# A change to a kernel

A Trainium2 kernel in raw Bass. Each change is traced through the code before it is run; then its result is given, and at the end why.

## The inputs

From the reference program:

~~~python
D_MODEL = 1024
BATCH = 1
SEQ = 1024
DEPTH = 2
DEC_BATCH = 1
DEC_SEQ = 64
PAST_LEN = 128
CHUNK = 64
D_CONV = D_MODEL
CONV_W = 3
RET_HEADS = 4
RET_DK = D_MODEL // 8
RET_DV = D_MODEL // 4
D_QK = RET_HEADS * RET_DK
D_RV = RET_HEADS * RET_DV
IN_SIZES = (D_CONV, D_CONV, D_CONV, D_CONV, D_QK, D_QK, D_RV, D_RV, D_MODEL, D_MODEL)
D_IN = sum(IN_SIZES)
ROPE_BASE = 10000.0
EPS = 1e-6
kernel_name = "gated_shortconv_retention_stream_step"
_drawn_inputs = setup_inputs
def setup_inputs(seed: int = 0) -> dict:
    key = jax.random.key(seed)
    ks = jax.random.split(key, 12)
    f32 = jnp.float32
    x_prompt = jax.random.normal(ks[0], (BATCH, SEQ, D_MODEL), f32)
    x_sample = jax.random.normal(ks[1], (DEC_BATCH, DEC_SEQ, D_MODEL), f32)
    state_conv = jax.random.normal(ks[2], (DEPTH, DEC_BATCH, CONV_W - 1, D_CONV), f32)
    state_ret = 0.5 * jax.random.normal(ks[3], (DEPTH, DEC_BATCH, RET_HEADS, RET_DK, RET_DV), f32)
    norm_g = 1.0 + 0.02 * jax.random.normal(ks[4], (DEPTH, D_MODEL), f32)
    w_in = jax.random.normal(ks[5], (DEPTH, D_MODEL, D_IN), f32) * D_MODEL ** -0.5
    conv_w = jax.random.normal(ks[6], (DEPTH, CONV_W, D_CONV), f32) * CONV_W ** -0.5
    w_a = jax.random.normal(ks[7], (DEPTH, D_CONV, D_MODEL), f32) * D_CONV ** -0.5
    w_r = jax.random.normal(ks[8], (DEPTH, D_RV, D_MODEL), f32) * D_RV ** -0.5
    w_o = jax.random.normal(ks[9], (DEPTH, D_MODEL, D_MODEL), f32) * D_MODEL ** -0.5
    final_g = 1.0 + 0.02 * jax.random.normal(ks[10], (D_MODEL,), f32)
    return {"x_prompt": x_prompt, "x_sample": x_sample, "state_conv": state_conv,
            "state_ret": state_ret, "norm_g": norm_g, "w_in": w_in, "conv_w": conv_w,
            "w_a": w_a, "w_r": w_r, "w_o": w_o, "final_g": final_g}
def setup_inputs(seed=0):
    import zlib
    import numpy as np
    out = dict(_drawn_inputs(seed))
    spreads = {}
    factors = {}
    for name, (base, spread) in spreads.items():
        noise = np.random.default_rng([zlib.crc32(name.encode()), seed]).standard_normal(out[name].shape)
        drawn = base * np.exp(spread * noise) if base else spread * noise
        out[name] = __import__('jax').numpy.asarray(drawn.astype(out[name].dtype))
    for name, factor in factors.items():
        out[name] = (out[name] * factor).astype(out[name].dtype)
    return out
~~~

## The kernel

This version passes the check below. Parts that the changes do not touch are left out, as marked.

~~~python
import concourse.bass as bass
from concourse import mybir
from contextlib import ExitStack
F32 = mybir.dt.float32
F32R = mybir.dt.float32r
ALU = mybir.AluOpType
ACT = mybir.ActivationFunctionType
ds = bass.ds
P = 128
D = 1024
KT = D // P
SEQ, DEC, PAST = 1024, 64, 128
LAYERS = 2
HEADS, DK, DV = 4, 128, 256
CHUNK = 128
NCH = SEQ // CHUNK
GAP = SEQ
SAMP = SEQ + 2
TAIL = SAMP + DEC
COLS = TAIL + 2
BANK = 512
THIRD = COLS // 3
EPS = 1e-6
OPEN = 1
HC, B_, C_, ZA, Q_, K_, V_, ZR, GA, GR = 0, 1024, 2048, 3072, 4096, 4608, 5120, 6144, 7168, 8192
WL = 96
UL = 120
BL = 52
# ... lines 29 to 31 left out
NHC = 134
PG, PW, PF, PS = 0, 16, 64, 72
NPAR = 104
def build(nc, x_prompt, x_sample, state_conv, state_ret, norm_g, w_in, conv_w, w_a, w_r, w_o, final_g,
          rope_c, head_c, ident_c, y_prompt, y_sample, conv_p, ret_p, conv_s, ret_s, x_keep):
    with ExitStack() as ctx:
# ... lines 38 to 40 left out
        def place(name, shape, dtype, offset=None):
            n = 4
            for s in shape[1:]:
                n *= s
            if dtype == mybir.dt.bfloat16:
                n //= 2
            if offset is None:
                offset = at[0]
                at[0] += (n + 31) // 32 * 32
            return nc.alloc_sbuf_tensor_at(name, shape, dtype, offset=base + offset), (offset + n + 31) // 32 * 32
# ... lines 51 to 67 stand in the diff
        kT, _ = place("kT", [P, COLS], F32, offset=e)
        S, e = place("S", [P, NCH + 2, DV], F32, offset=e)
        V, e = place("V", [P, NCH + 1, DV], F32, offset=e)
        K, e = place("K", [P, NCH + 1, DK], F32, offset=e)
        Pr, e = place("Pr", [P, NCH + 1, CHUNK], F32, offset=e)
        zs, e = place("zs", [P, 2, COLS], F32, offset=e)
        rope, e = place("rope", [P, 2, COLS], F32, offset=e)
        junk = []
        for c in range(4):
            t, e2 = place(f"junk{c}", [P, DV], mybir.dt.bfloat16, offset=e if c < 3 else None)
            junk.append(t)
            e = e2 if c < 3 else e
        assert e <= area + 2 * KT * TILE
        w_raw = [place(f"w_raw{s}", [P, D], F32)[0] for s in range(2)]
        w_hi = [place(f"w_hi{s}", [P, D], F32R)[0] for s in range(2)]
        w_lo = [place(f"w_lo{s}", [P, D], F32R)[0] for s in range(2)]
        T0, _ = place("T0", [P, COLS], F32)
        t1_at = at[0]
        U, _ = place("U", [P, COLS + 4], F32)
        par_rows, _ = place("par_rows", [P, P], F32, offset=t1_at + 64)
        T1 = U[:, 2:2 + COLS]
        ident, _ = place("ident", [P, P + 2], F32)
        ones, _ = place("ones", [P, P], F32)
        par, _ = place("par", [P, NPAR], F32)
        hc, _ = place("hc", [P, NHC], F32)
        conv_keep, _ = place("conv_keep", [P, 2, 2, KT], F32)
        sums, _ = place("sums", [P, 9], F32)
        means, _ = place("means", [P, 9], F32)
        power, _ = place("power", [P, 9], F32)
        rstds, _ = place("rstds", [P, 9], F32)
        neg_half, _ = place("neg_half", [P, 9], F32)
        zero, _ = place("zero", [P, 1], F32)
        assert at[0] <= nc.sbuf_usable_end - base, (at[0], nc.sbuf_usable_end - base)
        I = ident[:, 2:2 + P]
        ps = ctx.enter_context(nc.psum_tensor("ps", [P, 8, BANK], F32))
        psf = ps[:, :, :].rearrange("p b n -> p (b n)")
        def slot(s):
            return ps[:, 3 * s:3 * s + 3, 0:THIRD]
        def cols(a):
            return a.rearrange("p (c n) -> p c n", c=3)
        small = psf[:, 6 * BANK:8 * BANK]
        small_k = small.rearrange("p (c n) -> p c n", n=CHUNK)
        small_v = small.rearrange("p (c n) -> p c n", n=DV)
        k_s = ps[0:DEC, 6, 0:DK]
        v_s = ps[0:DEC, 6, DK:DK + DV]
        score_s = ps[0:DEC, 7, 0:DEC]
        o_s = ps[:, 6, 0:2 * DEC].rearrange("p (v n) -> p v n", v=2)
# ... lines 115 to 120 stand in the diff
        gaps_set = sem("gaps_set")
# ... lines 122 to 127 stand in the diff
        weights_hi = sem("weights_hi")
        weights_split = sem("weights_split")
        weights_started = sem("weights_started")
        unit_done = sem("unit_done")
# ... lines 132 to 134 left out
        ssq_cleared = sem("ssq_cleared")
        squared = sem("squared")
        ssq_added = sem("ssq_added")
        norm_summed = sem("norm_summed")
        mean_ready = sem("mean_ready")
        norm_power = sem("norm_power")
        diag_ready = sem("diag_ready")
        rstd_spread = sem("rstd_spread")
        rstd_copied = sem("rstd_copied")
        normed = sem("normed")
# ... lines 145 to 152 left out
        swapped = sem("swapped")
        swapped_sin = sem("swapped_sin")
        roped = sem("roped")
# ... lines 156 to 176 left out
        a_split = sem("a_split")
        merged = sem("merged")
        m_hi_ready = sem("m_hi_ready")
# ... lines 180 to 186 stand in the diff
        def head_bases(l, h):
            if isinstance(h, int) and h == 0:
                return l * WL, l * (UL // 2), l * BL
            return l * WL + h * 8 - 2, l * (UL // 2) + h * 7 - 4, l * BL + h * 13 - 3
        B_KT, B_SC, B_V0, B_V1, B_X, B_KVA, B_KVB, B_S, B_OA, B_OB = range(10)
# ... lines 192 to 197 stand in the diff
            def load(n, s, src, shape_k, first=False):
                if not first:
                    sp.wait_ge(weights_split, n - 1)
                sp.dma_start(w_raw[s][:, :].rearrange("p (k n) -> p k n", k=shape_k), src).then_inc(weights_loaded[s], 16)
# ... lines 202 to 205 left out
            def loads_head(l, h, j0=0):
                wb, _, _ = head_bases(l, h)
# ... lines 208 to 217 left out
            for l in range(LAYERS):
                if l == 0:
                    sp.wait_ge(x_cols_act, 5)
                    sp.wait_ge(x_cols_dve, 4)
                    for g in range(4):
                        sp.dma_start(x_keep[:, 2 * g:2 * g + 2, :], x[:, 2 * g:2 * g + 2, :]).then_inc(x_stored, 16)
                sp.wait_ge(x_stored, 64 * (l + 1))
                sp.wait_ge(h_ready, KT * (l + 1))
                sp.dma_start(rope[:, :, :], rope_c.rearrange("a p n -> p a n")).then_inc(rope_loaded, 16)
                loads_head(l, 0, j0=2)
                with sp.Fori(1, HEADS) as h:
# ... lines 229 to 233 left out
                with sp.Fori(1, KT // 2) as i:
                    for j in range(2):
                        load(l * WL + W_GR + i * 2 + j, j, w_in_at(l, GR + i * (2 * P) + j * P), KT)
                with sp.Fori(0, KT) as m:
                    for j, part in enumerate((HC, C_, B_, ZA)):
                        load(l * WL + W_A + m * 4 + j, j % 2, w_in_at(l, part + m * P), KT)
                with sp.Fori(0, KT) as m:
                    sp.wait_ge(weights_split, l * WL + W_AG + m * 2)
                    load(0, 0, w_in_at(l, GA + m * P), KT, first=True)
                    load(0, 1, w_a[l, :, ds(m * P, P)].rearrange("(k p) n -> p k n", p=P), KT, first=True)
                for j in range(2):
                    load(l * WL + W_O + j, j, w_o[l, :, j * P:(j + 1) * P].rearrange("(k p) n -> p k n", p=P), KT)
# ... lines 246 to 251 stand in the diff
                        sp.dma_start(conv_p[l, 0, row].rearrange("(k p) -> p k", p=P), conv_keep[:, 0, row, :]).then_inc(conv_stored, 16)
                        sp.dma_start(conv_s[l, 0, row].rearrange("(k p) -> p k", p=P), conv_keep[:, 1, row, :]).then_inc(conv_stored, 16)
                with sp.Fori(1, KT // 2) as i:
                    for j in range(2):
                        load(l * WL + W_O + i * 2 + j, j, w_o[l, :, ds(i * (2 * P) + j * P, P)].rearrange("(k p) n -> p k n", p=P), KT)
                if l < LAYERS - 1:
                    for j, col in enumerate((K_, Q_)):
                        load((l + 1) * WL + j, j, w_in_at(l + 1, col), KT)
                    for g in range(4):
                        sp.wait_ge(slot_read[0], l * (UL // 2) + U_O // 2 + g + 1 + OPEN)
                        sp.wait_ge(slot_read[1], l * (UL // 2) + U_O // 2 + g + 1 + OPEN)
                        sp.dma_start(x_keep[:, 2 * g:2 * g + 2, :], x[:, 2 * g:2 * g + 2, :]).then_inc(x_stored, 16)
# ... lines 264 to 274 stand in the diff
        def _(pool):
            nc.gpsimd.memset(ones[:, :], 1.0).then_inc(ones_set, 1)
            nc.gpsimd.memset(neg_half[:, :], -0.5).then_inc(ones_set, 1)
            nc.gpsimd.memset(zero[:, :], 0.0).then_inc(ones_set, 1)
            pool.wait_ge(ones_set, 3)
            def split(n, n2, s, units_before=None):
# ... lines 281 to 285 left out
                nc.gpsimd.tensor_tensor(w_hi[s][:, :], w_raw[s][:, :], zero[:, 0:1].to_broadcast([P, D]), ALU.add).then_inc(weights_hi, 1)
# ... lines 287 to 289 left out
            def norm_rstd(k):
                pool.wait_ge(mean_ready, k + 1)
                nc.gpsimd.tensor_tensor(power[:, :], means[:, :], neg_half[:, :], ALU.pow).then_inc(norm_power, 1)
            def o_pow(i, rows, c0, n):
                pool.wait_ge(o_mean, i + 1)
                nc.gpsimd.tensor_tensor(power[0:rows, c0:c0 + n], means[0:rows, c0:c0 + n],
                                        neg_half[0:rows, c0:c0 + n], ALU.pow).then_inc(o_power, 1)
            def head(l, h):
                wb, _, _ = head_bases(l, h)
# ... lines 299 to 304 left out
                split(wb + last, w2 + last // 2, 0)
                o_pow(n3, DEC, 8, 1)
                o_pow(n3 + 1, P, 0, 4)
# ... lines 308 to 315 stand in the diff
                split(l * WL + W_GR - 1, l * (WL // 2) + W_GR // 2 - 1, 1)
                with pool.Fori(W_GR // 2, WL // 2) as i:
                    for j in range(2):
                        split(l * WL + i * 2 + j, l * (WL // 2) + i, j)
            norm_rstd(LAYERS)
# ... lines 321 to 346 stand in the diff
                nc.scalar.activation(rstd_row[:, :], rstd_cols, ACT.Copy).then_inc(rstd_copied, 1)
            def output_high(b):
                act.wait_ge(small_read, b + 1 + OPEN)
                nc.scalar.activation(o_hi[:, :, SAMP:TAIL], T1s, ACT.Copy).then_inc(o_hi_ready, 1)
                for v in range(2):
                    act.wait_ge(small_read, b + v + 2 + OPEN)
                    nc.scalar.activation(o_hi[:, v, 0:SEQ], T1[:, 0:SEQ], ACT.Copy).then_inc(o_hi_ready, 1)
            def head(l, h):
                _, u2, bb = head_bases(l, h)
                first = isinstance(h, int)
                n = l * HEADS + h
                b0 = bb if first else bb + 3
                uv = 2 if first else 10
                def unit(j):
                    act.wait_ge(unit_done, u2 * 2 + j + 1 + OPEN)
                def batch(b):
                    act.wait_ge(small_done, b + 1)
                act.wait_ge(small_read, bb + OPEN)
                act.dma_start(hc[:, :], head_c[ds(h, 1)].rearrange("a p n -> (a p) n")).then_inc(head_loaded, 16)
                act.wait_ge(states_stored, n * 32 + OPEN)
                act.dma_start(S[:, NCH + 1, :], state_ret[ds(l, 1), 0, ds(h, 1)].rearrange("a b p n -> (a b p) n")).then_inc(state_loaded, 16)
# ... lines 368 to 375 stand in the diff
                swap(1, 1.0)
                batch(b0 + B_KT)
                act.wait_ge(head_loaded, n * 16 + 16)
                nc.scalar.activation(K[:, 0:NCH, :], small_k, ACT.Identity, scale=hc[:, KDEC:KDEC + 1]).then_inc(small_read, 1)
                for v, t in enumerate((T0[:, :], T1)):
                    unit(uv + v)
                    if v == 0:
                        act.wait_ge(roped, n * 2 + 2 + OPEN)
                    else:
                        act.wait_ge(o_split, n * 3 + OPEN)
                    nc.scalar.activation(cols(t), slot(v), ACT.Copy).then_inc(slot_read[v], 1)
                    batch(b0 + B_V0 + v)
                    nc.scalar.activation(V[:, 0:NCH, v * P:(v + 1) * P], small_k, ACT.Copy).then_inc(small_read, 1)
                batch(b0 + B_X)
                nc.scalar.activation(K[0:DEC, NCH, :], k_s, ACT.Identity, scale=hc[0:DEC, KDECS:KDECS + 1])
                nc.scalar.activation(V[0:DEC, NCH, :], v_s, ACT.Copy).then_inc(sample_copied, 1)
                unit(uv + 2)
                nc.scalar.activation(cols(zs[:, 0, :]), slot(0), ACT.Sigmoid).then_inc(z_gate, 1)
                batch(b0 + B_S)
                nc.scalar.activation(junk[0][0:DEC, :], small_v[0:DEC, 2, :], ACT.Square, accum_out=sums[0:DEC, 8:9]).then_inc(o_squared, 1)
                for g in range(2):
                    batch(b0 + B_OA + g)
                    for c in range(4):
                        i = nc.scalar.activation(junk[c][:, :], small_v[:, c, :], ACT.Square, accum_out=sums[:, 4 * g + c:4 * g + c + 1])
                    i.then_inc(o_squared, 1)
                    if g == 0:
                        unit(uv + 3)
                        nc.scalar.activation(cols(zs[:, 1, :]), slot(1), ACT.Sigmoid).then_inc(z_gate, 1)
# ... lines 404 to 406 left out
            with act.Fori(0, LAYERS) as l:
                copy_rstd(l)
                for m in range(KT):
                    act.wait_ge(normed, l * KT + m + 1)
                    nc.scalar.activation(act_hi[:, m, :], (T0[:, :], T1)[m % 2], ACT.Copy).then_inc(h_hi_ready, 1)
# ... lines 412 to 417 left out
                for j in range(2):
                    act.wait_ge(unit_done, l * UL + U_GR - 8 + j + 1 + OPEN)
                    act.wait_ge(o_split, (l * HEADS + HEADS) * 3 + OPEN)
                    nc.scalar.activation(cols((T0[:, :], T1)[j]), slot(j), ACT.Sigmoid).then_inc(slot_read[j], 1)
                with act.Fori(1, KT // 2) as i:
                    for j in range(2):
                        act.wait_ge(unit_done, l * UL + U_GR + i * 2 + j + 1 + OPEN)
                        act.wait_ge(r_gated, l * KT + i * 2 + j + OPEN)
                        nc.scalar.activation(cols((T0[:, :], T1)[j]), slot(j), ACT.Sigmoid).then_inc(slot_read[j], 1)
                act.wait_ge(r_gated, l * KT + KT + OPEN)
                act.wait_ge(states_stored, (l + 1) * (32 * HEADS) + OPEN)
                with act.Fori(0, KT) as m:
# ... lines 430 to 433 left out
                    nc.scalar.activation(cols(T0[:, :]), slot(0), ACT.Copy).then_inc(slot_read[0], 1)
                    act.wait_ge(u_ready, t + 1)
                    nc.scalar.activation(T0[:, :], T1, ACT.Identity, scale=par[:, ds(l * 24 + m + (PW + 16), 1)]).then_inc(conv_first, 1)
                    act.wait_ge(unit_done, u2 * 2 + 4 + OPEN)
                    act.wait_ge(conv_third, t + 1)
                    nc.scalar.activation(cols(T1), slot(1), ACT.Sigmoid).then_inc(a_gate, 1)
                    act.wait_ge(a_product, t + 1)
                    nc.scalar.activation(prod_hi[:, ds(m, 1), :].rearrange("p a n -> p (a n)"), T0[:, :], ACT.Copy).then_inc(a_hi_ready, 1)
                act.wait_ge(a_split, l * KT + KT + OPEN)
                def gate_a(l, m):
                    act.wait_ge(unit_done, l * UL + U_AG + m * 2 + 1 + OPEN)
                    act.wait_ge(merged, l * KT + m + OPEN)
                    nc.scalar.activation(cols(T0[:, :]), slot(0), ACT.Sigmoid).then_inc(slot_read[0], 1)
                with act.Fori(0, KT - 1) as m:
                    gate_a(l, m)
                gate_a(l, KT - 1)
                for m in range(KT):
                    act.wait_ge(merged, l * KT + m + 1 + OPEN)
                    nc.scalar.activation(act_hi[:, m, :], r[:, m, :], ACT.Copy).then_inc(m_hi_ready, 1)
# ... lines 453 to 466 stand in the diff
            for free in (small_read, slot_read[0], slot_read[1], roped, ssq_added, r_gated, a_split, merged, o_split):
                dve.sem_inc(free, OPEN)
            V_.memset(x[:, :, GAP:SAMP], 0.0).then_inc(gaps_set, 1)
            V_.memset(x[:, :, TAIL:COLS], 0.0).then_inc(gaps_set, 1)
            V_.memset(means[:, :], 1.0).then_inc(gaps_set, 1)
            for c in range(1, NCH + 1, 2):
# ... lines 473 to 492 stand in the diff
            def gated_output(hn, b):
                dve.wait_ge(small_done, b + 1)
                V_.tensor_tensor(T1s, o_s, zs[:, :, SAMP:TAIL], ALU.mult).then_inc(small_read, 1)
                dve.wait_ge(o_hi_ready, hn * 3 + 1)
                V_.tensor_tensor(o_lo[:, :, SAMP:TAIL], T1s, o_hi[:, :, SAMP:TAIL].bitcast(F32), ALU.subtract).then_inc(o_split, 1)
                for v in range(2):
                    dve.wait_ge(small_done, b + v + 2)
                    dve.wait_ge(o_split, hn * 3 + v + 1 + OPEN)
                    V_.tensor_tensor(T1[:, 0:SEQ], small, zs[:, v, 0:SEQ], ALU.mult).then_inc(small_read, 1)
                    dve.wait_ge(o_hi_ready, hn * 3 + v + 2)
                    V_.tensor_tensor(o_lo[:, v, 0:SEQ], T1[:, 0:SEQ], o_hi[:, v, 0:SEQ].bitcast(F32), ALU.subtract).then_inc(o_split, 1)
            def head(l, h):
                _, u2, bb = head_bases(l, h)
                first = isinstance(h, int)
                n = l * HEADS + h
                b0 = bb if first else bb + 3
                uv = 2 if first else 10
                def unit(j):
                    dve.wait_ge(unit_done, u2 * 2 + j + 1 + OPEN)
                def batch(b):
# ... lines 513 to 522 stand in the diff
                    V_.tensor_tensor(cols(r[:, w, :]), slot(w % 2), cols(r[:, w, :]), ALU.add).then_inc(slot_read[w % 2], 1)
                def scan(c, last):
                    if c == 0:
                        i = V_.tensor_copy(S[:, 0, :], small_v[:, 0, :])
                    else:
                        i = V_.scalar_tensor_tensor(S[:, c, :], S[:, c - 1, :], hc[:, G128:G128 + 1], small_v[:, c % 4, :], ALU.mult, ALU.add)
                    i.then_inc(small_read if last else scanned, 1)
                def normalise(k, rows, c0, nch, src):
                    dve.wait_ge(o_squared, n * 3 + k + 1)
                    V_.tensor_scalar(means[0:rows, c0:c0 + nch], sums[0:rows, c0:c0 + nch], hc[0:rows, OA_:OA_ + 1], EPS, ALU.mult, ALU.add).then_inc(o_mean, 1)
                    dve.wait_ge(o_power, n * 3 + k + 1)
                    V_.tensor_scalar(rstds[0:rows, c0:c0 + nch], power[0:rows, c0:c0 + nch], hc[0:rows, OB_:OB_ + 1], None, ALU.mult).then_inc(o_rstd, 1)
                    dve.wait_ge(o_rstd, n * 3 + k + 1)
                    V_.tensor_tensor(V[0:rows, c0:c0 + nch, :], src, rstds[0:rows, c0:c0 + nch, None].to_broadcast([rows, nch, DV]), ALU.mult).then_inc(small_read, 1)
                dve.wait_ge(rope_loaded, l * 16 + 16)
                if not first:
                    dve.wait_ge(slot_read[1], u2 + OPEN)
                    gated_output(n - 1, bb)
# ... lines 541 to 547 left out
                V_.tensor_tensor(Pr[:, 0:NCH, :], small_k, hc[:, None, MASK:MASK + CHUNK].to_broadcast([P, NCH, CHUNK]), ALU.mult).then_inc(small_read, 1)
                batch(b0 + B_X)
                dve.wait_ge(sample_copied, n + 1)
                V_.tensor_tensor(Pr[0:DEC, NCH, 0:DEC], score_s, hc[0:DEC, MASK:MASK + DEC], ALU.mult).then_inc(small_read, 1)
                def silu(v):
                    unit(uv + 2 + v)
                    dve.wait_ge(z_gate, n * 2 + v + 1)
                    V_.tensor_tensor(cols(zs[:, v, :]), slot(v), cols(zs[:, v, :]), ALU.mult).then_inc(slot_read[v], 1)
# ... lines 556 to 569 left out
                V_.scalar_tensor_tensor(S[:, NCH, :], S[:, NCH + 1, :], hc[:, G64:G64 + 1], small_v[:, 0, :], ALU.mult, ALU.add).then_inc(sample_state, 1)
# ... lines 571 to 576 left out
            with dve.Fori(0, LAYERS) as l:
                norm_scale(l)
                dve.wait_ge(rstd_copied, l + 1)
                def normal_tile(m):
                    V_.scalar_tensor_tensor((T0[:, :], T1)[m % 2], x[:, m, :], par[:, ds(l * KT + m + PG, 1)], rstd_row[:, :], ALU.mult, ALU.mult).then_inc(normed, 1)
                normal_tile(0)
                for m in range(KT):
# ... lines 584 to 588 left out
                    V_.tensor_tensor(act_lo[:, m, :], (T0[:, :], T1)[m % 2], act_hi[:, m, :].bitcast(F32), ALU.subtract).then_inc(h_ready, 1)
                V_.memset(r[:, :, :], 0.0).then_inc(r_cleared, 1)
                dve.wait_ge(x_stored, l * 64 + 64)
                for half in (o_hi, o_lo):
                    V_.memset(half[:, :, GAP:SAMP].bitcast(F32), 0.0)
                    V_.memset(half[:, :, TAIL:COLS].bitcast(F32), 0.0).then_inc(r_cleared, 1)
# ... lines 595 to 599 left out
                for w in range(KT):
                    dve.wait_ge(unit_done, l * UL + U_GR - 6 + w + 1 + OPEN)
                    V_.tensor_tensor(cols(r[:, w, :]), slot(w % 2), cols(r[:, w, :]), ALU.add).then_inc(slot_read[w % 2], 1)
                for j in range(2):
                    dve.wait_ge(slot_read[j], l * (UL // 2) + (U_GR - 8) // 2 + 5 + OPEN)
                    V_.tensor_tensor(r[:, j, :], r[:, j, :], (T0[:, :], T1)[j], ALU.mult).then_inc(r_gated, 1)
                with dve.Fori(1, KT // 2) as i:
                    for j in range(2):
                        dve.wait_ge(slot_read[j], l * (UL // 2) + U_GR // 2 + i + 1 + OPEN)
                        rm = r[:, ds(i * 2 + j, 1), :].rearrange("p a n -> p (a n)")
                        V_.tensor_tensor(rm, rm, (T0[:, :], T1)[j], ALU.mult).then_inc(r_gated, 1)
                with dve.Fori(0, KT) as m:
# ... lines 612 to 615 left out
                    V_.tensor_tensor(cols(T1), slot(1), cols(T0[:, :]), ALU.mult).then_inc(slot_read[1], 1)
# ... lines 617 to 619 left out
                    V_.tensor_copy(conv_keep[:, 1, :, ds(m, 1)].rearrange("p r a -> p (r a)"), T1[:, TAIL - 2:TAIL]).then_inc(conv_kept, 1)
                    V_.tensor_copy(T1[:, GAP:GAP + 1], par[:, ds(l * 16 + m + PS, 1)])
                    V_.tensor_copy(T1[:, GAP + 1:GAP + 2], par[:, ds(l * 16 + m + (PS + 8), 1)]).then_inc(u_ready, 1)
                    dve.wait_ge(conv_first, t + 1)
                    V_.scalar_tensor_tensor(T0[:, :], U[:, 1:1 + COLS], par[:, ds(l * 24 + m + (PW + 8), 1)], T0[:, :], ALU.mult, ALU.add).then_inc(conv_second, 1)
                    dve.wait_ge(conv_second, t + 1)
                    V_.scalar_tensor_tensor(T0[:, :], U[:, 0:COLS], par[:, ds(l * 24 + m + PW, 1)], T0[:, :], ALU.mult, ALU.add).then_inc(conv_third, 1)
                    dve.wait_ge(unit_done, u2 * 2 + 3 + OPEN)
                    dve.wait_ge(conv_third, t + 1)
                    V_.tensor_tensor(cols(T0[:, :]), slot(0), cols(T0[:, :]), ALU.mult).then_inc(slot_read[0], 1)
                    dve.wait_ge(a_gate, t + 1)
                    dve.wait_ge(slot_read[0], u2 + 2 + OPEN)
                    V_.tensor_tensor(cols(T0[:, :]), slot(1), cols(T0[:, :]), ALU.mult).then_inc(slot_read[1], 1)
                    dve.wait_ge(slot_read[1], u2 + 2 + OPEN)
                    V_.tensor_tensor(T0[:, :], T0[:, :], T1, ALU.mult).then_inc(a_product, 1)
                    dve.wait_ge(a_hi_ready, t + 1)
                    V_.tensor_tensor(prod_lo[:, ds(m, 1), :].rearrange("p a n -> p (a n)"), T0[:, :],
                                     prod_hi[:, ds(m, 1), :].rearrange("p a n -> p (a n)").bitcast(F32), ALU.subtract).then_inc(a_split, 1)
                def merge(l, m, rm):
# ... lines 639 to 641 left out
                    V_.tensor_tensor(cols(T1), slot(1), cols(T0[:, :]), ALU.mult).then_inc(slot_read[1], 1)
                    dve.wait_ge(slot_read[1], u2 + 1 + OPEN)
                    V_.tensor_tensor(rm, rm, T1, ALU.add).then_inc(merged, 1)
# ... lines 645 to 647 left out
                with dve.Fori(0, KT - 1) as m:
                    merge(l, m, r[:, ds(m, 1), :].rearrange("p a n -> p (a n)"))
                for m in range(KT - 1):
                    merged_low(m)
# ... lines 652 to 676 stand in the diff
                    pe.wait_ge((x_cols_act, x_cols_dve)[c % 2], c // 2)
                _, n = chunk_cols(c)
                src = x_rows[:, c, :] if c < NCH else T0[0:DEC, 0:D]
                for k in range(KT):
# ... lines 681 to 694 stand in the diff
            def tile_products(s, ws, hi, lo, k, ktiles, a):
                terms = ((w_hi[ws], hi), (w_hi[ws], lo), (w_lo[ws], hi))
                done = []
                for t, (w, b) in enumerate(terms):
                    for c in range(3):
                        done.append(mm(ps[:, 3 * s + c, 0:THIRD], w[:, a:a + P], b[:, k, c * THIRD:(c + 1) * THIRD],
                                       start=(k == 0 and t == 0), stop=(k == ktiles - 1 and t == 2)))
                return done
            def unit(n, u2, s, hi=act_hi, lo=act_lo, between={}, ready=None):
                pe.wait_ge(weights_split, n + 1)
                pe.wait_ge(slot_read[s], u2 + OPEN)
                for k in range(KT):
                    if k in between:
                        between[k]()
                    if ready is not None:
                        ready(k)
                    done = tile_products(s, s, hi, lo, k, KT, k * P)
                    if k == 0:
                        done[0].then_inc(weights_started, 1)
                done[-1].then_inc(unit_done, 1)
            def first_units(l):
                for s in range(2):
                    pe.wait_ge(weights_split, l * WL + s + 1)
                    pe.wait_ge(rstd_copied, l + 1)
# ... lines 719 to 738 left out
            def turn_output_sample(b):
                pe.wait_ge(small_read, b + OPEN)
                for v in range(2):
                    i = mm(o_s[:, v, :], V[0:DEC, NCH, v * P:(v + 1) * P], I[0:DEC, 0:DEC], start=True, stop=True)
                i.then_inc(small_done, 1)
            def turn_output(v, b):
                pe.wait_ge(small_read, b + OPEN)
                for c in range(NCH):
# ... lines 747 to 753 stand in the diff
                first = isinstance(h, int)
                n = l * HEADS + h
                b0 = bb if first else bb + 3
                n1, u1 = (n0 + 2, u2 + 1) if first else (n0 + 4, u2 + 5)
                def turn_keys():
                    pe.wait_ge(small_read, b0 + B_KT + OPEN)
                    pe.wait_ge(roped, n * 2 + 1 + OPEN)
                    for c in range(NCH):
                        i = nc.tensor.transpose(small_k[:, c, :], kT[:, c * CHUNK:(c + 1) * CHUNK], I)
                    i.then_inc(small_done, 1)
                def scores():
                    pe.wait_ge(small_read, b0 + B_SC + OPEN)
                    pe.wait_ge(roped, n * 2 + 2 + OPEN)
                    for c in range(NCH):
                        a = c * CHUNK
                        i = mm(small_k[:, c, :], kT[:, a:a + CHUNK], qT[:, a:a + CHUNK], start=True, stop=True)
                    i.then_inc(small_done, 1)
                def turn_values(v):
                    pe.wait_ge(small_read, b0 + B_V0 + v + OPEN)
                    pe.wait_ge(slot_read[v], u1 + 1 + OPEN)
                    for c in range(NCH):
                        i = nc.tensor.transpose(small_k[:, c, :], (T0[:, :], T1)[v][:, c * CHUNK:(c + 1) * CHUNK], I)
                    i.then_inc(small_done, 1)
                def sample_batch():
                    pe.wait_ge(small_read, b0 + B_X + OPEN)
                    mm(score_s, kT[:, SAMP:TAIL], qT[:, SAMP:TAIL], start=True, stop=True)
                    nc.tensor.transpose(k_s, kT[:, SAMP:TAIL], I)
                    for v, src in enumerate((T0[:, :], T1)):
                        i = nc.tensor.transpose(v_s[:, v * P:(v + 1) * P], src[:, SAMP:TAIL], I)
                    i.then_inc(small_done, 1)
                def keys_by_values(g):
                    pe.wait_ge(small_read, b0 + B_KVA + g + OPEN)
                    for c in range(4):
                        i = mm(small_v[:, c, :], K[:, 4 * g + c, :], V[:, 4 * g + c, :], start=True, stop=True)
                    i.then_inc(small_done, 1)
                def sample_output():
                    pe.wait_ge(small_read, b0 + B_S + OPEN)
                    pe.wait_ge(state_loaded, n * 16 + 16)
                    mm(small_v[:, 0, :], K[0:DEC, NCH, :], V[0:DEC, NCH, :], start=True, stop=True)
                    mm(small_v[0:DEC, 2, :], Pr[0:DEC, NCH, 0:DEC], V[0:DEC, NCH, :], start=True, stop=False)
                    mm(small_v[0:DEC, 2, :], qT[:, SAMP:TAIL], S[:, NCH + 1, :], start=False, stop=True).then_inc(small_done, 1)
                def outputs(g):
                    pe.wait_ge(small_read, b0 + B_OA + g + OPEN)
                    for c in range(4 * g, 4 * g + 4):
                        i = mm(small_v[:, c % 4, :], Pr[:, c, :], V[:, c, :], start=True, stop=c == 0)
                        if c:
                            i = mm(small_v[:, c % 4, :], qT[:, c * CHUNK:(c + 1) * CHUNK], S[:, c - 1, :], start=False, stop=True)
                    i.then_inc(small_done, 1)
                if first:
                    first_units(l)
                else:
                    unit(n0, u2, 0, between=output_batches(bb))
                    unit(n0 + 1, u2, 1)
                    for w in range(KT):
                        w_r_unit(n0 + 2, u2 + 1, w, n * 3)
# ... lines 809 to 818 stand in the diff
                for j in range(2):
                    unit(l * WL + W_GR - 2 + j, l * (UL // 2) + (U_GR - 8) // 2, j,
                         between=output_batches(l * BL + BL - 3) if j == 0 else {})
                for w in range(KT):
                    w_r_unit(l * WL + W_GR, l * (UL // 2) + (U_GR - 6) // 2, w, (l * HEADS + HEADS) * 3)
                with pe.Fori(1, KT // 2) as i:
                    for j in range(2):
                        unit(l * WL + W_GR + i * 2 + j, l * (UL // 2) + U_GR // 2 + i, j)
                with pe.Fori(0, KT) as m:
                    for j in range(4):
                        unit(l * WL + W_A + m * 4 + j, l * (UL // 2) + U_A // 2 + m * 2 + j // 2, j % 2)
                with pe.Fori(0, KT) as m:
                    unit(l * WL + W_AG + m * 2, l * (UL // 2) + U_AG // 2 + m, 0)
                    pe.wait_ge(a_split, l * KT + KT + OPEN)
                    unit(l * WL + W_AG + m * 2 + 1, l * (UL // 2) + U_AG // 2 + m, 1, prod_hi, prod_lo)
                for j in range(2):
                    unit(l * WL + W_O + j, l * (UL // 2) + U_O // 2, j,
                         ready=(lambda k: pe.wait_ge(m_split, l * KT + k + 1)) if j == 0 else None)
# ... lines 837 to 851 stand in the diff
         (LAYERS, 1, 2, D), (LAYERS, 1, HEADS, DK, DV)]
def shape_constants(np):
    half = DK // 2
    pos = np.zeros(COLS, np.float32)
    pos[0:SEQ] = np.arange(SEQ)
    pos[SAMP:TAIL] = PAST + np.arange(DEC)
    inv = (1.0 / (10000.0 ** (np.arange(half, dtype=np.float32) / half))).astype(np.float32)
    ang = (inv[:, None] * pos[None, :]).astype(np.float32).astype(np.float64)
    rope = np.zeros((2, P, COLS), np.float32)
    rope[0, 0:half] = rope[0, half:] = np.cos(ang)
    rope[1, 0:half] = -np.sin(ang)
    rope[1, half:] = np.sin(ang)
    heads = np.zeros((HEADS, P, NHC), np.float32)
    i = np.arange(CHUNK, dtype=np.float64)
    for h in range(HEADS):
# ... lines 867 to 869 left out
        heads[h, 0:DEC, KDECS] = g ** (DEC - 1 - i[0:DEC])
# ... lines 871 to 873 left out
        heads[h, :, G64] = g ** DEC
    ident = np.zeros((P, P + 2), np.float32)
    ident[:, 2:] = np.eye(P, dtype=np.float32)
    return {"rope_c": rope, "head_c": heads, "ident_c": ident}
# ... lines 878 to 897 left out
~~~

## The check

Each version is built for the chip and then run in the instruction-level simulator with its race detector on. The run must end, and the outputs must be finite and agree with the reference within bounds. A version can fail by a data race, a semaphore race, a deadlock, NaN or inf, wrong values, a read of memory that it has not written, or a refusal by the build. The simulator fills memory that was never written with NaN and refuses most reads of bytes that still belong to an earlier tile.

## Change 1, to the kernel above

~~~diff
--- before.py
+++ after.py
@@ -51,17 +51,18 @@
         TILE = COLS * 4
         act_hi, _ = place("act_hi", [P, KT, COLS], F32R)
         act_lo, _ = place("act_lo", [P, KT, COLS], F32R)
-        y_rows, _ = place("y_rows", [P, 2, D], F32, offset=0)
+        y_rows, _ = place("y_rows", [P, NCH + 1, D], F32, offset=0)
+        row_squares, _ = place("row_squares", [P, NCH + 1, D], mybir.dt.bfloat16, offset=0)
         r_at = at[0]
         r, _ = place("r", [P, KT, COLS], F32)
         x_rows, _ = place("x_rows", [P, NCH, D], F32, offset=r_at)
-        yT, _ = place("yT", [P, KT, COLS], F32, offset=r_at)
         area = at[0]
         at[0] += 2 * KT * TILE
         x, _ = place("x", [P, KT, COLS], F32, offset=area)
         prod_hi, e = place("prod_hi", [P, KT, COLS], F32R, offset=area)
         prod_lo, _ = place("prod_lo", [P, KT, COLS], F32R, offset=e)
         rstd_row, _ = place("rstd_row", [P, COLS], F32, offset=area + KT * TILE)
+        g_rows, _ = place("g_rows", [P, D], F32, offset=area + KT * TILE)
         o_hi, e = place("o_hi", [P, 2, COLS], F32R, offset=area)
         o_lo, e = place("o_lo", [P, 2, COLS], F32R, offset=e)
         qT, e = place("qT", [P, COLS], F32, offset=e)
@@ -115,6 +116,7 @@
         T1s = T1[:, 0:2 * DEC].rearrange("p (v n) -> p v n", v=2)
         def sem(name):
             return ctx.enter_context(nc.semaphore(name))
+        ident_loaded = sem("ident_loaded")
         consts_loaded = sem("consts_loaded")
         ones_set = sem("ones_set")
         rows_loaded = [sem(f"rows_loaded{c}") for c in range(NCH + 1)]
@@ -122,6 +124,8 @@
         params_turned = sem("params_turned")
         params_ready = sem("params_ready")
         rows_turned = sem("rows_turned")
+        rows_squared = sem("rows_squared")
+        u_cleared = sem("u_cleared")
         x_cols_act = sem("x_cols_act")
         x_cols_dve = sem("x_cols_dve")
         weights_loaded = [sem(f"weights_loaded{s}") for s in range(2)]
@@ -180,7 +184,8 @@
         m_split = sem("m_split")
         y_turned = sem("y_turned")
         y_read = sem("y_read")
-        y_stored = [sem(f"y_stored{s}") for s in range(2)]
+        y_stored = sem("y_stored")
+        g_loaded = sem("g_loaded")
         block = ctx.enter_context(nc.Block())
         def chunk_cols(c):
             return (c * CHUNK, CHUNK) if c < NCH else (SAMP, DEC)
@@ -192,6 +197,7 @@
         @block.sync
         def _(sp):
             sp.sem_inc(conv_stored, OPEN)
+            sp.dma_start(ident[:, :], ident_c).then_inc(ident_loaded, 16)
             for c in range(NCH):
                 sp.dma_start(x_rows[:, c, :], x_prompt[0, c * P:(c + 1) * P, :]).then_inc(rows_loaded[c], 16)
             sp.dma_start(T0[0:DEC, 0:D], x_sample[0]).then_inc(rows_loaded[NCH], 16)
@@ -246,6 +252,8 @@
                 sp.wait_ge(unit_done, l * UL + U_O + OPEN)
                 for g in range(4):
                     sp.dma_start(x[:, 2 * g:2 * g + 2, :], x_keep[:, 2 * g:2 * g + 2, :]).then_inc(x_loaded[g], 16)
+                if l == LAYERS - 1:
+                    sp.dma_start(g_rows[:, :], final_g.rearrange("(a n) -> a n", a=1).to_broadcast([P, D])).then_inc(g_loaded, 16)
                 sp.wait_ge(conv_kept, KT * (l + 1))
                 with nc.allow_non_contiguous_dma(reason="two rows of 1024 from feature-major columns"):
                     for row in range(2):
@@ -264,11 +272,10 @@
             for c in range(NCH + 1):
                 sp.wait_ge(y_read, c + 1)
                 if c < NCH:
-                    sp.dma_start(y_prompt[0, c * P:(c + 1) * P, :], y_rows[:, c % 2, :]).then_inc(y_stored[c % 2], 16)
+                    sp.dma_start(y_prompt[0, c * P:(c + 1) * P, :], y_rows[:, c, :]).then_inc(y_stored, 16)
                 else:
-                    sp.dma_start(y_sample[0], y_rows[0:DEC, c % 2, :]).then_inc(y_stored[c % 2], 16)
-            sp.wait_ge(y_stored[0], 16 * (NCH // 2 + 1))
-            sp.wait_ge(y_stored[1], 16 * (NCH // 2))
+                    sp.dma_start(y_sample[0], y_rows[0:DEC, c, :]).then_inc(y_stored, 16)
+            sp.wait_ge(y_stored, 16 * (NCH + 1))
             sp.wait_ge(conv_stored, 64 * LAYERS + OPEN)
             sp.wait_ge(states_stored, 32 * HEADS * LAYERS + OPEN)
         @block.gpsimd
@@ -308,8 +315,8 @@
                 o_pow(n3 + 2, P, 4, 4)
             with pool.Fori(0, LAYERS) as l:
                 split(l * WL, l * (WL // 2), 0)
+                norm_rstd(l)
                 split(l * WL + 1, l * (WL // 2), 1, l * UL)
-                norm_rstd(l)
                 head(l, 0)
                 with pool.Fori(1, HEADS) as h:
                     head(l, h)
@@ -321,26 +328,25 @@
         @block.scalar
         def _(act):
             act.sem_inc(states_stored, OPEN)
-            act.dma_start(ident[:, :], ident_c).then_inc(consts_loaded, 16)
             act.dma_start(par_rows[PG:PG + 16, :], norm_g.rearrange("l (k p) -> (l k) p", p=P)).then_inc(consts_loaded, 16)
             act.dma_start(par_rows[PW:PW + 48, :], conv_w.rearrange("l w (k p) -> (l w k) p", p=P)).then_inc(consts_loaded, 16)
             act.dma_start(par_rows[PF:PF + 8, :], final_g.rearrange("(k p) -> k p", p=P)).then_inc(consts_loaded, 16)
             act.dma_start(par_rows[PS:PS + 32, :], state_conv.rearrange("l b r (k p) -> (l b r k) p", p=P)).then_inc(consts_loaded, 16)
+            for c in range(NCH + 1):
+                act.wait_ge(rows_loaded[c], 16)
+                _, n = chunk_cols(c)
+                src = x_rows[:, c, :] if c < NCH else T0[0:DEC, 0:D]
+                nc.scalar.activation(row_squares[0:n, c, :], src, ACT.Square, accum_out=sums[0:n, c:c + 1]).then_inc(rows_squared, 1)
+                if c % 2 == 0:
+                    act.wait_ge(rows_turned, c + 1)
+                    a, n = chunk_cols(c)
+                    nc.scalar.activation(x[:, :, a:a + n], psf[:, 0:KT * n].rearrange("p (k n) -> p k n", k=KT),
+                                         ACT.Copy).then_inc(x_cols_act, 1)
             act.wait_ge(params_turned, 1)
             nc.scalar.activation(par[:, :], ps[:, 6, 0:NPAR], ACT.Copy).then_inc(params_ready, 1)
-            for c in range(0, NCH + 1, 2):
-                act.wait_ge(rows_turned, c + 1)
-                a, n = chunk_cols(c)
-                nc.scalar.activation(x[:, :, a:a + n], psf[:, 0:KT * n].rearrange("p (k n) -> p k n", k=KT),
-                                     ACT.Copy).then_inc(x_cols_act, 1)
             def square(k8, m):
                 act.wait_ge(ssq_added, k8 + m + OPEN)
                 nc.scalar.activation(T0[:, :], x[:, ds(m, 1), :].rearrange("p a n -> p (a n)"), ACT.Square).then_inc(squared, 1)
-            act.wait_ge(x_cols_act, 5)
-            act.wait_ge(x_cols_dve, 4)
-            act.wait_ge(gaps_set, 2)
-            with act.Fori(0, KT) as m:
-                square(0, m)
             rstd_cols = psf[:, 3 * BANK:3 * BANK + COLS]
             def copy_rstd(k):
                 act.wait_ge(rstd_spread, k + 1)
@@ -368,8 +374,7 @@
                 def swap(j, scale):
                     unit(j)
                     act.wait_ge(roped, n * 2 + j + OPEN)
-                    nc.scalar.activation(T0[0:64, :].rearrange("p (c n) -> p c n", c=3), slot(j)[64:128], ACT.Copy, scale=scale)
-                    nc.scalar.activation(T0[64:128, :].rearrange("p (c n) -> p c n", c=3), slot(j)[0:64], ACT.Copy, scale=scale).then_inc(swapped, 1)
+                    nc.scalar.activation(cols(T0[0:64, :]), slot(j)[64:128], ACT.Copy, scale=scale).then_inc(swapped, 1)
                 if not first:
                     output_high(bb)
                 swap(0, DK ** -0.5)
@@ -453,14 +458,7 @@
                 with act.Fori(0, KT // 2) as i:
                     for j in range(2):
                         act.wait_ge(slot_read[j], l * (UL // 2) + U_O // 2 + i + 1 + OPEN)
-                        square(l * KT + KT, i * 2 + j)
-            copy_rstd(LAYERS)
-            for c in range(0, NCH + 1, 1):
-                act.wait_ge(y_turned, c + 1)
-                if c >= 2:
-                    act.wait_ge(y_stored[c % 2], 16 * (c // 2))
-                rows = P if c < NCH else DEC
-                nc.scalar.activation(y_rows[0:rows, c % 2, :], psf[0:rows, 3 * BANK * (c % 2):3 * BANK * (c % 2) + D], ACT.Copy).then_inc(y_read, 1)
+                        square(l * KT, i * 2 + j)
         @block.vector
         def _(dve):
             V_ = nc.vector
@@ -473,20 +471,22 @@
                 dve.wait_ge(rows_turned, c + 1)
                 a, n = chunk_cols(c)
                 V_.tensor_copy(x[:, :, a:a + n], psf[:, 3 * BANK:3 * BANK + KT * n].rearrange("p (k n) -> p k n", k=KT)).then_inc(x_cols_dve, 1)
+            dve.wait_ge(rows_squared, NCH + 1)
+            V_.tensor_scalar(means[:, 0:NCH], sums[:, 0:NCH], 1.0 / D, EPS, ALU.mult, ALU.add)
+            V_.tensor_scalar(means[0:DEC, 8:9], sums[0:DEC, 8:9], 1.0 / D, EPS, ALU.mult, ALU.add).then_inc(mean_ready, 1)
             dve.wait_ge(params_ready, 1)
-            V_.memset(U[:, :], 0.0).then_inc(ssq_cleared, 1)
-            def add_squares(k, m):
-                dve.wait_ge(squared, k * KT + m + 1)
-                dve.wait_ge(ssq_added, k * KT + m + OPEN)
+            V_.memset(U[:, 0:2], 0.0).then_inc(u_cleared, 1)
+            dve.wait_ge(rows_turned, NCH + 1)
+            def add_squares(l, m):
+                dve.wait_ge(squared, l * KT + m + 1)
+                dve.wait_ge(ssq_added, l * KT + m + OPEN)
                 V_.tensor_tensor(T1, T1, T0[:, :], ALU.add).then_inc(ssq_added, 1)
-            dve.wait_ge(ssq_cleared, 1)
-            with dve.Fori(0, KT) as m:
-                add_squares(0, m)
-            def norm_scale(k):
-                dve.wait_ge(norm_summed, k + 1)
-                V_.tensor_scalar(means[:, 0:NCH], ps[:, 3, 0:NCH], 1.0 / D, EPS, ALU.mult, ALU.add)
-                V_.tensor_scalar(means[0:DEC, 8:9], ps[0:DEC, 3, 8:9], 1.0 / D, EPS, ALU.mult, ALU.add).then_inc(mean_ready, 1)
-                dve.wait_ge(norm_power, k + 1)
+            def norm_means(l):
+                dve.wait_ge(norm_summed, l + 1)
+                V_.tensor_scalar(means[:, 0:NCH], ps[:, 6, 0:NCH], 1.0 / D, EPS, ALU.mult, ALU.add)
+                V_.tensor_scalar(means[0:DEC, 8:9], ps[0:DEC, 6, 8:9], 1.0 / D, EPS, ALU.mult, ALU.add).then_inc(mean_ready, 1)
+            def norm_scale(l):
+                dve.wait_ge(norm_power, l + 1)
                 V_.tensor_tensor(T0[:, 0:SEQ].rearrange("p (c n) -> p c n", n=P), I[:, None, :].to_broadcast([P, NCH, P]),
                                  power[:, 0:NCH, None].to_broadcast([P, NCH, P]), ALU.mult)
                 V_.tensor_scalar(T0[0:DEC, GAP:COLS], ident[0:DEC, 0:DEC + 4], power[0:DEC, 8:9], None, ALU.mult).then_inc(diag_ready, 1)
@@ -513,10 +513,12 @@
                     dve.wait_ge(small_done, b + 1)
                 def rotate(j, out, scale):
                     unit(j)
+                    V_.tensor_scalar(cols(T0[64:128, :]), slot(j)[0:64], scale, None, ALU.mult)
                     dve.wait_ge(swapped, n * 2 + j + 1)
-                    V_.tensor_tensor(T0[:, :], T0[:, :], rope[:, 1, :], ALU.mult).then_inc(swapped_sin, 1)
                     V_.scalar_tensor_tensor(cols(out[:, :]), slot(j), scale, cols(rope[:, 0, :]), ALU.mult, ALU.mult).then_inc(slot_read[j], 1)
                     dve.wait_ge(slot_read[j], u2 + 1 + OPEN)
+                    V_.tensor_tensor(T0[:, :], T0[:, :], rope[:, 1, :], ALU.mult).then_inc(swapped_sin, 1)
+                    dve.wait_ge(swapped_sin, n * 2 + j + 1)
                     V_.tensor_tensor(out[:, :], out[:, :], T0[:, :], ALU.add).then_inc(roped, 1)
                 def add_r(w):
                     unit(2 + w)
@@ -652,25 +654,29 @@
                 merge(l, KT - 1, r[:, KT - 1, :])
                 merged_low(KT - 1)
                 V_.memset(T1, 0.0).then_inc(ssq_cleared, 1)
-                dve.wait_ge(ssq_cleared, l + 2)
+                dve.wait_ge(ssq_cleared, l + 1)
                 for g in range(4):
                     dve.wait_ge(x_loaded[g], l * 16 + 16)
                     for j in range(2):
                         m = 2 * g + j
                         dve.wait_ge(unit_done, l * UL + U_O + m + 1 + OPEN)
                         V_.tensor_tensor(cols(x[:, m, :]), slot(j), cols(x[:, m, :]), ALU.add).then_inc(slot_read[j], 1)
-                        add_squares(l + 1, m)
-            norm_scale(LAYERS)
-            dve.wait_ge(rstd_copied, LAYERS + 1)
-            for m in range(KT):
-                V_.scalar_tensor_tensor(yT[:, m, :], x[:, m, :], par[:, PF + m:PF + m + 1], rstd_row[:, :], ALU.mult, ALU.mult).then_inc(normed, 1)
+                        add_squares(l, m)
+                norm_means(l)
+            dve.wait_ge(norm_power, LAYERS + 1)
+            dve.wait_ge(g_loaded, 16)
+            for c in range(NCH + 1):
+                dve.wait_ge(y_turned, c + 1)
+                n = P if c < NCH else DEC
+                a = 3 * BANK * (c % 2)
+                V_.scalar_tensor_tensor(y_rows[0:n, c, :], psf[0:n, a:a + D], power[0:n, c:c + 1], g_rows[0:n, :],
+                                        ALU.mult, ALU.mult).then_inc(y_read, 1)
         @block.tensor
         def _(pe):
             mm = nc.tensor.matmul
             pe.sem_inc(weights_started, OPEN)
             pe.sem_inc(unit_done, OPEN)
-            pe.wait_ge(consts_loaded, 80)
-            nc.tensor.transpose(ps[:, 6, 0:NPAR], par_rows[0:NPAR, :], I[0:NPAR, 0:NPAR]).then_inc(params_turned, 1)
+            pe.wait_ge(ident_loaded, 16)
             for c in range(NCH + 1):
                 pe.wait_ge(rows_loaded[c], 16)
                 if c >= 2:
@@ -681,14 +687,17 @@
                     a = 3 * BANK * (c % 2) + k * n
                     i = nc.tensor.transpose(psf[:, a:a + n], src[:, k * P:(k + 1) * P], I[0:n, 0:n])
                 i.then_inc(rows_turned, 1)
-            def norm_sums(k):
-                pe.wait_ge(ssq_added, (k + 1) * KT + OPEN)
-                pe.wait_ge(ones_set, 1)
+            pe.wait_ge(consts_loaded, 64)
+            nc.tensor.transpose(ps[:, 6, 0:NPAR], par_rows[0:NPAR, :], I[0:NPAR, 0:NPAR]).then_inc(params_turned, 1)
+            pe.wait_ge(ones_set, 1)
+            def norm_sums(l):
+                pe.wait_ge(ssq_added, l * KT + KT + OPEN)
                 for c in range(NCH + 1):
                     a, n = chunk_cols(c)
-                    i = mm(ps[0:n, 3, c:c + 1], T1[:, a:a + n], ones[:, 0:1], start=True, stop=True)
+                    i = mm(ps[0:n, 6, c:c + 1], T1[:, a:a + n], ones[:, 0:1], start=True, stop=True)
                 i.then_inc(norm_summed, 1)
-                pe.wait_ge(diag_ready, k + 1)
+            def norm_spread(l):
+                pe.wait_ge(diag_ready, l + 1)
                 for c in range(NCH):
                     mm(psf[:, 3 * BANK + c * P:3 * BANK + (c + 1) * P], ones[:, :], T0[:, c * P:(c + 1) * P], start=True, stop=True)
                 mm(psf[:, 5 * BANK:5 * BANK + DEC + 4], ones[0:DEC, :], T0[0:DEC, GAP:COLS], start=True, stop=True).then_inc(rstd_spread, 1)
@@ -747,7 +756,7 @@
                     i = nc.tensor.transpose(small_k[:, c, :], V[:, c, v * P:(v + 1) * P], I)
                 i.then_inc(small_done, 1)
             def output_batches(bb):
-                return {2: lambda: turn_output_sample(bb), 5: lambda: turn_output(0, bb + 1),
+                return {4: lambda: turn_output_sample(bb), 5: lambda: turn_output(0, bb + 1),
                         7: lambda: turn_output(1, bb + 2)}
             def head(l, h):
                 n0, u2, bb = head_bases(l, h)
@@ -809,10 +818,10 @@
                 unit(n1, u1, 0, between={5: turn_keys, 7: scores} if first else {2: turn_keys, 6: scores})
                 unit(n1 + 1, u1, 1, between={3: lambda: turn_values(0)})
                 unit(n1 + 2, u1 + 1, 0, between={2: lambda: turn_values(1), 4: sample_batch, 6: lambda: keys_by_values(0)})
-                unit(n1 + 3, u1 + 1, 1, between={1: lambda: keys_by_values(1), 3: sample_output, 5: lambda: outputs(0)})
+                unit(n1 + 3, u1 + 1, 1, between={0: lambda: keys_by_values(1), 2: sample_output, 4: lambda: outputs(0)})
                 outputs(1)
             with pe.Fori(0, LAYERS) as l:
-                norm_sums(l)
+                norm_spread(l)
                 head(l, 0)
                 with pe.Fori(1, HEADS) as h:
                     head(l, h)
@@ -837,15 +846,14 @@
                 with pe.Fori(1, KT // 2) as i:
                     for j in range(2):
                         unit(l * WL + W_O + i * 2 + j, l * (UL // 2) + U_O // 2 + i, j)
-            norm_sums(LAYERS)
-            pe.wait_ge(normed, (LAYERS + 1) * KT)
+                norm_sums(l)
             for c in range(NCH + 1):
                 if c >= 2:
                     pe.wait_ge(y_read, c - 1)
                 a, n = chunk_cols(c)
                 for k in range(KT):
                     o = 3 * BANK * (c % 2) + k * P
-                    i = nc.tensor.transpose(psf[0:n, o:o + P], yT[:, k, a:a + n], I)
+                    i = nc.tensor.transpose(psf[0:n, o:o + P], x[:, k, a:a + n], I)
                 i.then_inc(y_turned, 1)
 _INS = ["x_prompt", "x_sample", "state_conv", "state_ret", "norm_g", "w_in", "conv_w", "w_a", "w_r", "w_o", "final_g"]
 _OUTS = [(1, SEQ, D), (1, DEC, D), (LAYERS, 1, 2, D), (LAYERS, 1, HEADS, DK, DV),
~~~

### Trace

**Step 1. Hunks in order.**
- Placement: `y_rows` grows to 9 rows at offset 0; bf16 `row_squares` at offset 0; `yT` goes; `g_rows` sits at `area + KT * TILE`.
- Semaphores: `ident_loaded`, `rows_squared`, `u_cleared`, `g_loaded` are new; `y_stored` becomes one.
- SP: loads ident first, loads `g_rows` in the last layer, stores nine `y_rows` slots.
- Pool: `norm_rstd(l)` comes before the second split.
- ACT: row squares at startup; the initial column squares, the last `copy_rstd` and the y copies go; `swap` does half.
- DVE: first means from `sums`; `U[:, 0:2]` cleared; `norm_means` split off; `rotate` writes `T0[64:128]`; final scaling from PSUM.
- PE: parameters turned after rows; `norm_sums` moves to bank 6 and the layer's end; `between` positions shift; the final transposes read `x`.

**Step 2. Space and overlays.** COLS is 1092, TILE 4368 bytes, `act_hi` 34944 bytes. `row_squares` takes 9·1024·2 = 18432 bytes inside `act_hi`. Its writer is ACT, and ACT writes `act_hi` later only behind its wait on `normed`, which DVE raises after its own wait for `rows_squared` 9. `y_rows` takes 36864 bytes, reaching into `act_lo`. Its writes wait on `y_turned`, and PE issues those transposes after every unit; the Trainium skill's TensorE page states that matmuls complete in program order. `at[0]` does not move.

**Step 3. Startup cycle?** ACT at c=0 squares, waits `rows_turned` 1, copies; at c=1 it only squares; at c=2 it waits `rows_turned` 3. PE at c=2 waits `x_cols_act` 1, at c=3 `x_cols_dve` 1, at c=8 `x_cols_act` 4. Each is produced by chunk c-2, so the ring advances. PE waits `consts_loaded` 64 only after the rows; four DMAs of 16 remain on it. Ident has its own 16. ACT waits `params_turned` after its loop, and PE needs nothing from ACT after the last row except earlier copies. No cycle.

**Step 4. Does DVE read `x` before ACT's copy of chunk 8?** `rows_squared` 9 is raised before that copy, so it does not cover the copy. But `dve.wait_ge(params_ready, 1)` is raised by ACT's `par` copy, which follows the loop on a strict FIFO. That closes it for `normal_tile`.

**Step 5. First overwrites of T0, `x_rows`, `par_rows`.** T0 holds the sample rows. `norm_scale(0)` writes T0 after DVE waited `rows_squared` 9 (ACT's read) and `rows_turned` 9 (PE's read). The same two waits protect `x_rows` from the `r` memset. `par_rows` begins 64 bytes into U, while `U[:, 0:2]` is 8 bytes; T1 is written first by `normal_tile(1)`, after `params_ready`.

Is the smaller clear enough? The convolution reads `U[:, 1:1+COLS]` and `U[:, 0:COLS]`, so columns 0 and 1 plus T1. The two trailing columns are read by no printed line. T1 itself is fully written by the normal tiles and by `V_.memset(T1, 0.0)`.

**Step 6. The first rstd.** `sums[0:n, c]` holds token row sums, the same layout as the old column results. `means[64:128, 8]` keeps 1.0 from the memset, so `pow` over nine columns has all operands. The bf16 elementwise output with an fp32 accumulator has the form used with `junk`.

**Step 7. Counts.** `mean_ready` is 1 at startup, 2 and 3 from `norm_means(0)` and `(1)`. Pool waits l+1, then 3. `norm_power` likewise reaches 3. `ssq_added` is OPEN plus 8 per layer; `norm_sums(l)` waits `l*KT + KT + OPEN`, ACT's `square(l*KT, m)` waits `l*KT + m + OPEN`, `add_squares` waits `squared` `l*KT+m+1`. `ssq_cleared` loses its initial raise, and the wait is l+1. `diag_ready` and `rstd_copied` are needed only to 2.

**Step 8. Pool order.** At l=1, pool splits weight 96, then waits `mean_ready` 2. That needs the units up to 95, whose splits lie before it. The body of `split` is partly left out, but the moved wait asks for nothing from split 97. No cycle shows.

**Step 9. Bank 6 for sums.** Earlier small-bank reads on DVE precede `ssq_added`; ACT's were consumed through earlier small-bank handshakes. Each sum is one start-and-stop matmul, so the bank-wide bit clearing described in the PSUM page loses no partial sum. The next bank-6 writer is `turn_keys`, behind `roped`, which DVE raises after `norm_means`. `norm_spread` in banks 3 to 5 waits `diag_ready`, after DVE's slot reads.

**Step 10. `swap` and `rotate`.** ACT reads `slot(j)[64:128]` while DVE may read `slot(j)[0:64]` of the same banks. A conflict? The PSUM page reports that different 32-partition quadrants of one bank run clean; here quadrants 2,3 face 0,1. DVE reads the full slot only after `swapped`.

T0 halves are disjoint. For n=0, j=0, DVE's write follows the normalised tiles it saw copied; for later heads, `unit(0)` follows PE's transposes of T0. For j=1, the preceding reader is DVE itself, and ACT waits `roped`. Reading T0 back: the `slot_read[j]` wait covers the unsignalled `tensor_scalar`, which is earlier in FIFO order; then `swapped_sin` n*2+j+1 covers the product. The caller's scale argument for `rotate` is left out; the existing main term uses the same parameter.

**Step 11. `between` moves.** `keys_by_values(1)` at k=0 now precedes that unit's `weights_started`. It needs DVE's read of the KVA batch, whose printed prerequisites are ACT copies and earlier units, not a later split. `sample_output` at 2 and `outputs(0)` at 4 follow that signal, so the pool's `o_pow` after a split can still proceed. The DVE order in lines 556 to 569 is left out. `turn_output_sample` at 4 still precedes 5.

**Step 12. Ending.** `g_rows` is loaded after `unit_done` reaches U_O, so all `prod_lo` reads are over; `x` ends exactly where `g_rows` begins. DVE waits `g_loaded` 16. Final transposes follow `norm_sums(1)`, behind the final x additions. Chunk 0 uses banks 0,1, chunk 1 banks 3,4; at c=2 PE waits `y_read` 1, at c=8 `y_read` 7. The scaling has one PSUM tensor, a per-token `power` scalar and one SBUF tensor. Nine private slots need no reuse wait, and the total 144 is awaited.

**Step 13. Forecast.** No fault was found. The riskiest access is the concurrent half-slot read in `swap`/`rotate`, closed by disjoint quadrants and then by `dve.wait_ge(swapped, n * 2 + j + 1)`. The next is DVE's read of chunk 8, closed by `params_ready`. The version is expected to pass.

Verdict before the run: it passes the check (chance of passing: 82 in 100).

### Result

The version failed with a data race.

~~~text
RaceCondition: Single-core race (core 0)
WRITE(T0_80) without proper synchronization with prior op READ(T0_80) which is DVE instruction #37, but this WRITE is only synchronized with DVE instructions through #36.
Prior Instruction I-1576 : DVE TensorTensor wait:S[swapped_sin]>=R[DVE_tmp_1567] out=[dt.float32@kT_63_set:[[1092, 128], [1, 1092]]] in=[dt.float32@kT_63_set:[[1092, 128], [1, 1092]], dt.float32@T0_80_set:[[1092, 128], [1, 1092]]] op=AluOpType.add  update:S[roped]++1
Current Instruction I-1580 : DVE TensorScalarPtr wait:S[unit_done]>=R[DVE_tmp_1577] out=[dt.float32@T0_80_set+69888:[[1092, 64], [1, 1092]]] in=[dt.float32@ps_set+1536:[[4096, 64], [512, 3], [1, 364]], 1] op0=AluOpType.mult reverse0=False op1=AluOpType.bypass reverse1=False apply_transpose=False is_tensor_scalar_addr=False is_scalar_tensor_tensor=False is_tensor_tensor_scan=False negate_second_output=False 
~~~

## Trying a fix

Step 10 reached this access but dismissed it with "the preceding reader is DVE itself". I-1576, DVE instruction #37, is the add of `rotate` at j=0; I-1580 is the new `T0[64:128]` write at j=1, covered only through #36. That write needs its own `roped` wait.

~~~diff
--- before.py
+++ after.py
@@ -514,4 +514,5 @@
                 def rotate(j, out, scale):
                     unit(j)
+                    dve.wait_ge(roped, n * 2 + j + OPEN)
                     V_.tensor_scalar(cols(T0[64:128, :]), slot(j)[0:64], scale, None, ALU.mult)
                     dve.wait_ge(swapped, n * 2 + j + 1)
~~~

At j=1 the wait asks for `n * 2 + 1 + OPEN`, the count that the j=0 add raises, so the read of T0 is complete before the overwrite. At j=0 it asks only for adds of earlier heads, or for OPEN, so it cannot deadlock. No count or byte of space changes. What remains is a second fault, hidden so far, in the later heads, the moved `between` batches or the new ending. Chance of passing: 83 in 100.

The patched version passed the check.

The run confirms that the `roped` wait in `rotate` removes the reported race, and the check finds no second fault behind it; the patched version was not run on a chip. The patch cures the fault. At j=0 the count asked for has already been raised, by the DVE adds of earlier heads or, in the first head, by the opening `sem_inc`; at j=1 the write waits for the preceding add. The calls of `rotate` stand in left-out lines; that the j=1 write follows the j=0 add is shown by the message. ACT still fills the other half of T0 in parallel, as the change intended.

## Why change 1 failed

The rule comes from the message: the checker does not take DVE queue order as ordering a read before a later write. Before the change ACT wrote both halves of T0, behind `act.wait_ge(roped, n * 2 + j + OPEN)`; the change moved one half to DVE and left that wait on ACT alone.

On a chip the case is unclear. The Trainium skill's VectorE page says the next op does not start until the pipe empties, and its measured stale case is read-after-write; it also says a next op that is not held starts earlier. No write-after-read was measured there, and none was run on a chip here.

The trace in hindsight. Step 10 went wrong. The first half of its sentence on j=1 assumes that being on one engine orders a read before an overwrite; the second half concerns ACT's part of T0, not DVE's write to `T0[64:128]`.

The printed code showed otherwise: the kernel waits on DVE's own semaphores, for a read-after-write as in `dve.wait_ge(conv_second, t + 1)`, and for an overwrite of what DVE has just read as in `dve.wait_ge(o_split, hn * 3 + v + 1 + OPEN)` before the write of `T1[:, 0:SEQ]` in `gated_output`. No printed DVE line before the new write waits on `roped`. Taking the last add of j=0 and the `tensor_scalar` of j=1 as a pair would have shown no wait between them but `unit_done` in the printed lines, and the message lists no other on the write.

Step 10 was right about reading T0 back: the later `slot_read[j]` increment on the same engine and the wait on it cover the unsignalled `tensor_scalar`. Step 13 named the risky place rightly, but only for PSUM quadrants, not for T0.

To carry over. When a write moves to another engine, list the waits that guarded it on the old engine and find on the new one each of them or an order that covers the same access. For this checker a preceding read of the same bytes by an earlier instruction on the same VectorE queue must be covered by an explicit drain, or by a wait on its completion or on that of a later VectorE compute instruction, directly or through another engine that has waited for it.
